# A change to a kernel

A Trainium2 kernel in Tile. Each change is traced through the code before it is run; then its result is given, and at the end why.

## The inputs

From the reference program:

~~~python
D_MODEL = 1024
BATCH = 1
SEQ = 256
DEPTH = 1
CHUNK = 64
EPS = 1e-6
GLA_HEADS = 4
GLA_DK = 128
GLA_DV = 128
GLA_LOWRANK = 16
GLA_TAU = 16.0
GLA_QK = GLA_HEADS * GLA_DK
GLA_V = GLA_HEADS * GLA_DV
SGU_GROUPS = 4
SGU_GROUP_DIM = 128
SGU_BLOCK = 128
SGU_W = SGU_GROUPS * SGU_GROUP_DIM
PEER_HEADS = 8
PEER_DKEY = 256
PEER_NKEYS = 128
PEER_TOPK = 16
PEER_EXPERTS = PEER_NKEYS * PEER_NKEYS
PEER_TOKEN_BLOCK = 128
IN_COLS = (GLA_QK, GLA_QK, GLA_V, GLA_V, GLA_LOWRANK, SGU_W, SGU_W, D_MODEL, D_MODEL)
IN_WIDTH = sum(IN_COLS)
GRID_W = 64
CTX_LEN = 256
RET_HEADS = 4
RET_DK = 256
RET_DV = 512
RET_CHUNK = 128
FOURIER_GROUPS = 4
FOURIER_DG = 256
D_FF = 2816
ROPE_BASE = 10000.0
N_MOD = 9
RET_QK = RET_HEADS * RET_DK
RET_V = RET_HEADS * RET_DV
FOURIER_W = FOURIER_GROUPS * FOURIER_DG
IN_COLS_2 = 2 * RET_QK + 2 * RET_V + FOURIER_W + 2 * D_MODEL
_drawn_inputs = setup_inputs
def setup_inputs(seed=0):
    out = dict(first_inputs(seed))
    for name, value in second_inputs(seed + 1).items():
        if name != "x":
            out[name + "_2"] = value
    return out
def setup_inputs(seed=0):
    import zlib
    import numpy as np
    out = dict(_drawn_inputs(seed))
    spreads = {}
    factors = {'gla_norm_g': 3.865,
     'sgu_ln_g': 6.014,
     'sgu_ln_b': 6.093,
     'sgu_b': 3.85,
     'final_g': 2.771,
     'c_ctx_2': 3.789,
     'b_ada_2': 3.154,
     'norm_ffn1_2': 8.0,
     'norm_mix_2': 8.0,
     'ret_gn_w_2': 25.823,
     'norm_ffn2_2': 31.095,
     'norm_final_2': 8.103}
    for name, (base, spread) in spreads.items():
        noise = np.random.default_rng([zlib.crc32(name.encode()), seed]).standard_normal(out[name].shape)
        drawn = base * np.exp(spread * noise) if base else spread * noise
        out[name] = __import__('jax').numpy.asarray(drawn.astype(out[name].dtype))
    for name, factor in factors.items():
        out[name] = (out[name] * factor).astype(out[name].dtype)
    return out
~~~

## The kernel

This version passes the check below. Parts that the changes do not touch are left out, as marked.

~~~python
from contextlib import ExitStack
import numpy as np
import concourse.bacc as _bacc
import concourse.bass as bass
import concourse.tile as _tile
from concourse import mybir
from concourse._compat import with_exitstack
from concourse.bass_utils import run_bass_kernel_spmd as _run
F32 = mybir.dt.float32
F32R = mybir.dt.float32r
F16 = mybir.dt.float16
U16 = mybir.dt.uint16
# ... lines 13 to 16 left out
P = 128
T = 256
D = 1024
KD = D // P
EPS = 1e-6
NEG = -3.0e38
NFF = 22
GSCALE = 16384.0
RAW = 3
# ... lines 26 to 32 stand in the diff
VOFF = {}
_o = 0
for _n, _w in VEC:
    VOFF[_n] = _o
    _o += _w
NVEC = _o
ROW = [("sgu_ln_g", 512), ("sgu_ln_b", 512), ("sgu_b", 512), ("decay", 8)]
class Emit:
    def __init__(self, nc, raw, split, ahead_raw, ahead_split):
# ... lines 42 to 44 left out
        self.late, self.soon = [], []
    def later(self, fn, n=0):
        self.late.append([n, fn])
    def late_now(self, fn):
        fn()
    def now(self):
        fs, self.soon = self.soon, []
# ... lines 52 to 58 left out
    def flush(self):
# ... lines 60 to 63 left out
    def run(self, items, begin=None):
        nc = self.nc
        units = [a for it in items if it[0] == "w" for a in (it[1] if isinstance(it[1], list) else [it[1]])]
        rows = [it[1] for it in items if it[0] == "r"]
        raws, splits, rowt = {}, {}, {}
        nd = ns = up = nr = ur = 0
        def fetch():
# ... lines 71 to 79 left out
            while ns < len(units) and ns < min(up + self.ahead_split, nd):
                r = raws.pop(ns)
# ... lines 82 to 89 left out
        for kind, ap, fn in items:
# ... lines 91 to 93 left out
            elif kind == "r":
                fn(rowt.pop(ur))
                ur += 1
            elif isinstance(ap, list):
                fn([splits.pop(up + n) for n in range(len(ap))])
# ... lines 99 to 102 left out
            else:
                fn(*splits.pop(up))
# ... lines 105 to 119 left out
def merge(main, fill, first=0, every=1.0):
    out, k, acc = [], 0, 0.0
    n = 0
    for it in main:
        out.append(it)
        if it[0] == "e":
            continue
        n += 1
        if n <= first:
            continue
        acc += every
        while acc >= 1.0 and k < len(fill):
            out.append(fill[k])
# ... lines 133 to 135 left out
def over(a, at, last, b):
    at = {n: list(x) for n, x in at.items()}
    total, done = sum(c for c, _ in b), 0.0
    for c, x in b:
        done += c
        at.setdefault(min(last, int(last * done / total)), []).extend(x)
    out = []
    for i, it in enumerate(a):
        out += at.pop(i, []) + [it]
    assert not at, at.keys()
    return out
def spread(a, b):
    out, j = [], 0
    for i, it in enumerate(a):
# ... lines 150 to 153 left out
        out.append(it)
    return out
@with_exitstack
def body(ctx, tc, I, out):
    nc = tc.nc
    act, dve, pe, pool = nc.scalar, nc.vector, nc.tensor, nc.gpsimd
    const = ctx.enter_context(tc.tile_pool(name="const", bufs=1))
    rawp = ctx.enter_context(tc.tile_pool(name="rawp", bufs=RAW))
    splp = ctx.enter_context(tc.tile_pool(name="splp", bufs=3))
    npool = ctx.enter_context(tc.tile_pool(name="npool", bufs=1))
    psA = ctx.enter_context(tc.tile_pool(name="psA", bufs=4, space=PSUM))
    psB = ctx.enter_context(tc.tile_pool(name="psB", bufs=4, space=PSUM))
    ctx.enter_context(tc.manual_schedule())
    em = Emit(nc, rawp, splp, RAW, 3)
# ... lines 168 to 177 left out
        act.activation(out=dummy, in_=one, func=func)
    vec = const.tile([P, NVEC], F32, name="vec")
    modx = const.tile([P, 72], F32, name="modx")
    modc = const.tile([P, 40], F32, name="modc")
    def V(name):
        w = dict(VEC)[name]
        return vec[:, VOFF[name]:VOFF[name] + w]
    Sx = ExitStack()
# ... lines 186 to 192 stand in the diff
        pe.matmul(o, whi, xlo, start=False, stop=False)
        pe.matmul(o, wlo, xhi, start=False, stop=stop)
    NSCR = {"pa": 6, "pb": 3, "pd": 4}
    def scr(wk, shape=(P, 512)):
        return wk.tile(list(shape), F32, name="scr", tag="scr", bufs=NSCR[wk.name])
    def ones_sum(qs, bank=bankB):
        ps = bank()
        for j, q in enumerate(qs):
# ... lines 201 to 206 left out
    def rstd_of(ps, n, width, wk):
        r = scr(wk)[:, :width]
        act.activation(out=r, in_=ps[:, :width], func=AF.Sqrt, bias=eps[:, 0:1], scale=1.0 / n)
        r2 = scr(wk)[:, :width]
        dve.reciprocal(out=r2, in_=r)
        return r2
    def parts(x, gain, y, wk, ready=None, pairs=range(4)):
        qs = []
        def his(*ps):
            for p in ps or pairs:
                for d in (2 * p + 1, 2 * p):
                    if ready is not None:
                        ready(d)
                    act.activation(out=y[0][:, d, 0:T], in_=x[:, d, :], func=AF.Identity, scale=gain[:, d:d + 1])
# ... lines 221 to 225 left out
        def squares():
            for p in pairs:
                qs.append(scr(wk))
                act.activation(out=qs[-1], in_=x[:, 2 * p:2 * p + 2, :].rearrange("p a t -> p (a t)"), func=AF.Square)
        return his, lows, squares, qs
    def parts_of(x, gain, y, wk, ready, then=None):
        his, lows, squares, qs = parts(x, gain, y, wk, ready)
# ... lines 233 to 248 left out
    def late_norm(x, r, gain, n, of, when, shift=None, lag=1):
        def f(d):
            hi, lo = n()
            t = of(d)
# ... lines 253 to 266 left out
    def shift_parts(c0, y):
        sh = modx[:, c0:c0 + 8].unsqueeze(2).to_broadcast([P, KD, 2])
        act.copy(y[0][:, :, T:T + 2], sh)
        dve.tensor_tensor(out=y[1][:, :, T:T + 2], in0=sh, in1=y[0][:, :, T:T + 2], op=ALU.subtract)
    def root(ps, scale=1.0 / D, bias=None):
        r = npool.tile([P, T], F32, name="rr", tag="rr", bufs=1)
        act.activation(out=r, in_=ps[:, :T], func=AF.Sqrt, bias=(eps if bias is None else bias)[:, 0:1], scale=scale)
# ... lines 274 to 287 left out
        lo = pl.tile([P, KD, full], F32R, name=tag + "lo", tag=tag + "lo")
# ... lines 289 to 294 left out
    def split_half(src, hi, lo):
        act.activation(out=hi, in_=src, func=AF.Copy, scale=0.5)
        dve.scalar_tensor_tensor(out=lo, in0=src, scalar=0.5, in1=hi, op0=ALU.mult, op1=ALU.subtract)
    def chunks(o, hi, lo, x, width, order=range(KD)):
# ... lines 299 to 302 left out
    def fm(ap, x, evac, bank=bankB):
        def fn(hi, lo):
            ps = bank()
            chunks(ps[:, :T], hi, lo, x(), T)
            em.later(lambda: evac(ps))
        return ("w", ap, fn)
    def tm(aps, xs, evac, bank):
        box = {}
        items = []
        for u in range(4):
            def fn(hi, lo, u=u):
                if u == 0:
                    box["ps"] = [[bank() for _ in range(2)] for _ in xs]
                for kk in range(2):
                    k = 2 * u + kk
                    sl = slice(kk * 512, kk * 512 + 512)
                    for i, x in enumerate(xs):
                        xh, xl = x()
                        for t in range(2):
                            ts = slice(t * P, t * P + P)
                            o = box["ps"][i][t]
                            pe.matmul(o, xh[:, k, ts], hi[:, sl], start=k == 0, stop=False)
                            pe.matmul(o, xh[:, k, ts], lo[:, sl], start=False, stop=False)
                            pe.matmul(o, xl[:, k, ts], hi[:, sl], start=False, stop=k == KD - 1)
                if u == 3:
                    for i in range(len(xs)):
                        for t in range(2):
                            em.later(lambda i=i, t=t: evac(i, t, box["ps"][i][t]))
            items.append(("w", aps[u], fn))
        return items
    class Acc:
        def __init__(self, bank=bankA):
            self.b, self.bank = None, bank
        def step(self, hi, lo, xh, xl, first, last):
            if first:
                self.b = [self.bank() for _ in range(4)]
            for d in range(KD):
                sl = slice(d * P, d * P + P)
                o = self.b[d // 2][:, (d % 2) * T:(d % 2) * T + T]
                mm3(o, hi[:, sl], lo[:, sl], xh, xl, first and d % 2 == 0, last and d % 2 == 1)
# ... lines 343 to 355 left out
    def ffn(w13, w2, y, nx, wk, done, rest, early, ctx=None, mc=None):
        acc = Acc()
        hold = {}
        items = []
        def gate_c(j):
            ps = hold.pop(("c", j))
# ... lines 362 to 365 left out
        def gate(j):
            pa_, pb_ = hold.pop(("ps", j, 0)), hold.pop(("ps", j, 1))
            both = ctx is not None and j >= early
            if j < early:
# ... lines 370 to 398 left out
        def bank(j, half):
            if ctx is None:
                return bankA() if j == 2 else bankB()
            return bankA() if j == half == 1 else bankB()
        def up0(sp):
            if ctx is not None:
                c = hold["c", 0] = bankB()
                for n, (hi, lo) in enumerate(sp):
# ... lines 407 to 412 left out
        def up(j, half):
            def fn(hi, lo):
                ps = hold["ps", j, half] = bank(j, half)
                if j >= early:
                    w = T if ctx is None else 2 * T
                    chunks(ps[:, :w], hi, lo, nx(), w)
                else:
                    if ctx is not None:
                        if half == 1:
                            hold["c", j] = bankA()
                        chunks(hold["c", j][:, half * T:half * T + T], hi, lo, ctx(), T)
                    chunks(ps[:, :T + 2], hi, lo, y(), T + 2)
                if half == 0:
                    if j < early and ctx is not None:
# ... lines 427 to 429 left out
        def down(j):
            def fn(hi, lo):
                mh, ml = hold.pop(("m", j))
                acc.step(hi, lo, mh, ml, j == 0, j == NFF - 1)
                f = hold.pop(("low", j + 2), None)
                if f is not None and ctx is None and j + 2 == NFF - 1:
                    em.soon.append(f)
                elif f is not None:
# ... lines 438 to 445 left out
        for j in range(1, NFF):
            items.append(("w", w13[NFF + j], up(j, 1)))
            items.append(("w", w13[j], up(j, 0)))
            if ctx is not None and j > 1:
                items.append(("w", w2[j - 2], down(j - 2)))
            elif 2 < j < NFF - 1:
                for n in (0, 1) if j == 3 else (j - 2,):
                    items.append(("w", w2[n], down(n)))
        for n in range(NFF - 2 if ctx is not None else NFF - 3, NFF):
            items.append(("w", w2[n], down(n)))
# ... lines 456 to 459 left out
    pa = A.enter_context(tc.tile_pool(name="pa", bufs=1))
    hst = A.enter_context(tc.tile_pool(name="hst0", bufs=1))
    x0 = hst.tile([P, KD, T], F32, name="x0")
    nc.sync.dma_start(out=x0[:, 0:4, :], in_=I["x"][:, 0:4, :])
    act.dma_start(out=vec, in_=I["vec"])
# ... lines 465 to 470 left out
    def load_cs(queue, *ns):
        for n in ns or range(2):
            queue.dma_start(out=K["cs"][n], in_=I["cc"][n].partition_broadcast(P))
    def silu_cs():
# ... lines 475 to 480 left out
    iota = state.tile([P, P, 4], F16, name="iota")
    pool.iota(iota, pattern=[[1, P], [0, 4]], base=0, channel_multiplier=0, allow_small_or_imprecise_dtypes=True)
# ... lines 483 to 486 left out
    starts = state.tile([P, 16], F16, name="starts")
    dve.memset(starts[:, 0:1], 0.0)
    pool.iota(starts[:, 1:4], pattern=[[8, 3]], base=16, channel_multiplier=0, allow_small_or_imprecise_dtypes=True)
    pool.iota(starts[:, 4:8], pattern=[[4, 4]], base=40, channel_multiplier=0, allow_small_or_imprecise_dtypes=True)
    pool.iota(starts[:, 8:16], pattern=[[1, 8]], base=56, channel_multiplier=0, allow_small_or_imprecise_dtypes=True)
# ... lines 492 to 502 left out
    pool.dma_start(out=wgu, in_=I["wgu"])
# ... lines 504 to 506 left out
    def load_rest():
        for nm in rows:
            nc.sync.dma_start(out=rows[nm], in_=I[nm].partition_broadcast(P))
        nc.sync.dma_start(out=wsT, in_=I["wsT"])
        for n in range(2):
            nc.sync.dma_start(out=kT[n], in_=I[("k1", "k2")[n]])
    n1 = npair(npool, "n")
    def begin(fetch):
        his, lows, squares, S["q"] = parts(x0, V("norm1_g"), Y1(), pa)
        em.ahead_raw, em.ahead_split = 1, 0
        fetch()
        nc.sync.dma_start(out=x0[:, 4:8, :], in_=I["x"][:, 4:8, :])
        em.ahead_raw = RAW
# ... lines 520 to 525 left out
        em.ahead_split = 3
        em.later(lambda: (squares(), qsum(S["q"])))
        em.later(norm1, 2)
    def norm1():
        S["r"] = root(ones_sum(S["q"][:1], bankA))
        dve.reciprocal(out=S["r"], in_=S["r"])
        late_norm(x0, S["r"], V("norm1_g"), lambda: n1, lambda d: scr(pa)[:, :T], [0, 0, 1, 1, 2, 2, 3, 3])
# ... lines 533 to 535 left out
    pool.dma_start(out=dr, in_=I["decay"].partition_broadcast(P))
# ... lines 537 to 571 left out
    def ev_act(dst, func, scale=1.0):
        def f(j):
            def g(ps):
                act.activation(out=dst[:, j, :], in_=ps[:, :T], func=func, scale=scale)
# ... lines 576 to 581 left out
    def gla_z():
# ... lines 583 to 585 left out
        def exps():
            m, a = [], []
            for t in range(2):
                m.append(scr(pa))
                dve.tensor_scalar(out=m[t], in0=b[t], scalar1=0.0, scalar2=None, op0=ALU.min)
                a.append(scr(pa))
# ... lines 592 to 604 left out
    def gla_k(t):
        def f():
            ps = bankB()
            pe.matmul(ps, maskL, la[:, t, :], start=True, stop=True)
            def g():
                e = scr(pa)
# ... lines 611 to 615 left out
        ps = bankB()
# ... lines 617 to 640 left out
    def gla_o(p):
        def f():
# ... lines 643 to 649 left out
            sq = scr(pa)
# ... lines 651 to 656 left out
    def gla_n():
        ps = bankB()
# ... lines 659 to 662 left out
        def g():
            r = pa.tile([P, 8], F32, name="gr")
            act.activation(out=r, in_=ps[:, 0:8], func=AF.Sqrt, bias=eps[:, 0:1], scale=1.0 / 128)
            sgu_sd()
            table(AF.Gelu_apprx_tanh)
# ... lines 668 to 670 left out
    def gla_r(p):
        def f():
            dg = scr(pa, (P, 4, P))
# ... lines 674 to 676 left out
            def g():
                S["gb", p] = bankA()
                pe.matmul(S["gb", p], ones, dg.rearrange("p n t -> p (n t)"), start=True, stop=True)
            em.later(g, 1)
        return ("e", None, f)
    def gla_y(p):
        def f():
            o, r = S["go", p][0], S["gb", p]
# ... lines 685 to 705 left out
    def sgu_ln(t):
        def f():
            mv, sd = S["mv", t], S["sd", t]
            dve.reciprocal(out=sd[:, 1:2], in_=sd[:, 0:1])
            n = scr(pa)
            dve.scalar_tensor_tensor(out=mv[:, 1:2], in0=mv[:, 0:1], scalar=-1.0, in1=sd[:, 1:2],
                                     op0=ALU.mult, op1=ALU.mult)
            act.activation(out=n, in_=gsv[:, t, :], func=AF.Identity, scale=sd[:, 1:2], bias=mv[:, 1:2])
# ... lines 714 to 716 left out
    def sgu_mix(p):
        def f():
# ... lines 719 to 724 left out
            def h():
                m = scr(pa, (P, 2, 2, P))
                bs = rows["sgu_b"].rearrange("p (g i) -> p g i", g=4)[:, 2 * p:2 * p + 2, :]
                dve.tensor_tensor(out=m, in0=ps.rearrange("p (g b i) -> p g b i", g=2, b=2),
                                  in1=bs.unsqueeze(2).to_broadcast([P, 2, 2, P]), op=ALU.add)
# ... lines 730 to 734 left out
    def ev_gelu_tm(i, t, ps):
        act.activation(out=gsv[:, t, :], in_=ps, func=AF.Gelu_apprx_tanh)
    w1 = I["w1"]
    evsu = ev_act(gsu, AF.Gelu_apprx_tanh)
    evga, evgb = ev_act(sga, AF.Tanh, 0.5), ev_act(sgb, AF.Tanh, 0.5)
    def first_unit(hi, lo):
        ps, (yh, yl) = bankA(), Y1()
# ... lines 742 to 754 left out
    units += tm(w1[13:17], [X1], ev_gelu_tm, bankA) + [fm(w1[17 + j], X1, evsu(j)) for j in range(4)]
    units += [fm(w1[25 + j], X1, evga(j)) for j in range(8)] + [fm(w1[33 + j], X1, evgb(j)) for j in range(8)]
    mh = pa.tile([P, KD, T], F32R, name="mh")
    ml = pa.tile([P, KD, T], F32R, name="ml")
    def branch(u, y, is_b):
        def fn(hi, lo):
# ... lines 761 to 767 left out
            ps3 = ps.rearrange("p (a t) -> p a t", a=2)
            def g():
                if is_b:
                    dve.scalar_tensor_tensor(out=sgb[:, j2, :], in0=sgb[:, j2, :], scalar=1.0, in1=ps3,
                                             op0=ALU.add, op1=ALU.mult)
                else:
                    t = scr(pa, (P, 2, T))
                    dve.scalar_tensor_tensor(out=t, in0=sga[:, j2, :], scalar=1.0, in1=ps3,
# ... lines 776 to 780 left out
    wb = [("w", I["wb"][u], branch(u, yb, True)) for u in range(4)]
    units += wb + [("w", I["wa"][u], branch(u, ya, False)) for u in range(4)]
# ... lines 783 to 795 left out
    def norm2():
        S["r"] = root(ones_sum(S["q"][:1]))
        table(AF.Gelu_apprx_tanh)
        dve.reciprocal(out=S["r"], in_=S["r"])
        hT["n2"] = npair(npool, "n")
        late_norm(hres, S["r"], V("norm2_g"), X2, lambda d: hres[:, d, :], [0, 0, 0, 0, 0, 1, 1, 1])
    units += [("w", I["wo"][k], wout(k)) for k in range(KD)]
    E = lambda f: ("e", None, f)
    def first_rows():
        em.rows(lambda n: pa.tile([P, 1024], F32, name="row", tag="row", bufs=2), 2, len(ADA_A))
    at = {3: [E(lambda: load_cs(act, 0))], 5: [E(lambda: load_cs(act, 1))], 7: [E(load_rest)], 9: [E(silu_cs)],
          10: [E(gla_z)], 12: [E(first_rows)], 15: [gla_k(1), gla_k(0)], 18: [E(gla_dec)],
          20: [E(mask_w), gla_kv(0)], 21: [gla_kv(1)], 22: [gla_kv(2)], 23: [gla_kv(3)],
          26: [E(sgu_st), gla_o(0), gla_o(1)], 29: [E(gla_n)], 30: [sgu_ln(0)], 31: [sgu_ln(1)], 33: [gla_r(0)],
          34: [sgu_mix(0), sgu_mix(1)], 37: [gla_r(1)], 39: [gla_y(0)], 42: [gla_y(1)]}
    def ada(j):
        def fn(raw):
            def dot(dst, w):
                dve.tensor_tensor_reduce(out=K["junk"] if w else raw, in0=raw, in1=K["cs"][w], scale=1.0,
# ... lines 815 to 821 left out
        return ("r", I["ada"][j], fn)
    adas = [ada(j) for j in range(72)]
    items = []
    for n, u in enumerate(units):
        items += at.get(n, []) + [u]
        if n in ADA_A:
            items.append(adas[ADA_A.index(n)])
    B = {}
    Bx = ExitStack()
    Gx = ExitStack()
    i1T = state.tile([P, T], F16, name="i1T")
    i2T = state.tile([P, T], F16, name="i2T")
    ghT = state.tile([P, T], F16, name="ghT")
    glT = state.tile([P, T], F16, name="glT")
    def X2():
# ... lines 837 to 846 stand in the diff
                B["v", s_, t] = pb.tile([P, 8, 16], F32, name=f"v{s_}{t}")
                B["i", s_, t] = pb.tile([P, 8, 16], U16, name=f"i{s_}{t}")
        for t in range(2):
            B["vals", t] = pb.tile([P, 8, 16], F32, name=f"vals{t}")
            B["ci", t] = pb.tile([P, 8, 16], U16, name=f"ci{t}")
    def ctx_norm(name, c0, x, qs, n):
        st = {}
        def a():
# ... lines 855 to 858 left out
            for j, q in enumerate(st["q"]):
# ... lines 860 to 873 left out
    def score(j):
        def f():
            q = B.pop(("qc", j))
# ... lines 877 to 882 left out
            em.soon.append(g)
# ... lines 884 to 901 left out
    def cand(t):
        def f():
            c = B["p"].tile([P, 8, 64], F32, name="cand", tag="cand", bufs=1)
            for a0, na, nb, c0 in SEG:
                dve.tensor_tensor(
                    out=c[:, :, c0:c0 + na * nb].rearrange("p h (a b) -> p h a b", a=na),
                    in0=B["v", 0, t][:, :, a0:a0 + na].unsqueeze(3).to_broadcast([P, 8, na, nb]),
                    in1=B["v", 1, t][:, :, 0:nb].unsqueeze(2).to_broadcast([P, 8, na, nb]), op=ALU.add)
# ... lines 910 to 915 left out
    def pick(t, s_):
        def a():
            pb = B["p"]
            ci = B["ci", t].rearrange("p h k -> p (h k)")
            pos = pb.tile([P, P], F16, name="ppos", tag="ppos", bufs=1)
            key = pb.tile([P, 8, 16], F16, name="pkey", tag="pkey", bufs=1)
            dve.tensor_copy(key, B["i", s_, t])
            if s_ == 0:
                dve.tensor_copy(pos, ci)
                st = pb.tile([P, 8, 16], F16, name="pstep", tag="pstep", bufs=1)
# ... lines 926 to 928 left out
            else:
                u = [pb.tile([P, P], U16, name=f"pu{n}", tag=f"pu{n}", bufs=1) for n in range(2)]
# ... lines 931 to 938 left out
        def b():
            pos, key = B["eq"]
            eq = B["p"].tile([P, P, 16], F16, name="peq", tag="peq", bufs=1)
            dve.tensor_tensor(out=eq, in0=pos.unsqueeze(2).to_broadcast([P, P, 16]),
                              in1=(starts if s_ == 0 else iota[:, 0:16, 0]).unsqueeze(1).to_broadcast([P, P, 16]),
                              op=ALU.is_ge if s_ == 0 else ALU.is_equal)
            B["eq"] = (eq, key)
        def c():
            eq, key = B["eq"]
            eq4 = eq.rearrange("p (h k) a -> p h k a", h=8)
            dve.tensor_tensor(out=eq4, in0=eq4, in1=key.unsqueeze(2).to_broadcast([P, 8, 16, 16]), op=ALU.mult)
# ... lines 950 to 954 left out
    def gates(t):
        def a():
            pb = B["p"]
            v = B["vals", t]
            B["ge"] = pb.tile([P, 4, P], F32, name="ge", tag="cand", bufs=1)
            e = B["ge"][:, 0, :].rearrange("p (h k) -> p h k", h=8)
            dve.tensor_tensor(out=e, in0=v, in1=v[:, :, 0:1].to_broadcast([P, 8, 16]), op=ALU.subtract)
            act.activation(out=e, in_=e, func=AF.Exp)
            B["e"] = e
        def b():
            pb, e = B["p"], B["e"]
            sm = pb.tile([P, 8], F32, name="gs", tag="gs", bufs=1)
            dve.tensor_reduce(out=sm, in_=e, axis=AX.X, op=ALU.add)
            rc = pb.tile([P, 8], F32, name="gr", tag="gr", bufs=1)
            dve.reciprocal(out=rc, in_=sm)
            dve.tensor_scalar(out=rc, in0=rc, scalar1=GSCALE, scalar2=None, op0=ALU.mult)
            dve.tensor_tensor(out=e, in0=e, in1=rc.unsqueeze(2).to_broadcast([P, 8, 16]), op=ALU.mult)
            e2 = e.rearrange("p h k -> p (h k)")
            h16 = pb.tile([P, P], F16, name="gh16", tag="gh16", bufs=1)
# ... lines 974 to 979 left out
        def c():
            h32, l32 = B["hl"]
            ps = bankB()
            for n, src in enumerate((B["x", 0, t], B["x", 1, t], h32, l32)):
                pe.matmul(ps[:, n * P:n * P + P], src, ident, start=True, stop=True)
            def g():
                for n, dst in enumerate((i1T, i2T, ghT, glT)):
                    dve.tensor_copy(dst[:, t * P:t * P + P], ps[:, n * P:n * P + P])
# ... lines 988 to 1039 stand in the diff
            B["q4"] = B["p"].tile([P, 4, T], F32, name="q4", tag="peq", bufs=1)
        for n in ns:
            q = B["q4"][:, 2 * n:2 * n + 2, :] if n < 2 else scr(B["p"], (P, 2, T))
            dve.tensor_tensor(out=q, in0=S["qb"][n].rearrange("p (a t) -> p a t", a=2),
                              in1=S["r"].unsqueeze(1).to_broadcast([P, 2, T]), op=ALU.mult)
            for a, j in enumerate(QB[n]):
                B["qc", j] = q[:, a, :]
    QB = [(0, 2), (1, 3), (4, 5), (6, 7), (8, 9)]
    S["qb"] = []
    def q_bank(n):
        if n == len(S["qb"]):
            S["qb"].append(bankA() if n < 4 else bankB())
        return S["qb"][n]
    def first_units(sp):
        ps = [q_bank(n) for n in range(2)]
        mm3s([p[:, :T] for p in ps], sp, *Y1(), T)
        em.later(norm2, 1)
    def early_q(j):
        n, a = [(n, js.index(j)) for n, js in enumerate(QB) if j in js][0]
# ... lines 1059 to 1065 stand in the diff
        n = min(j - 1, sc + (3 if j > NQ else 0))
        items += [score(i) for i in range(sc, n)]
        sc = n
        if j > NQ and j % 2 == 0:
            items.append(topk(0, (j - NQ) // 2 - 1))
        items.append(fm(I["wq"][j], X2, ev_qc(j)))
    assert sc == 14, sc
    tk = [(2.1, [topk(0, 2)]), (2.1, [topk(0, 3)]), (2.1, [topk(0, 4)]), (2.1, [topk(0, 5)]), (2.1, [topk(0, 6)]), (6.0, []), (2.1, [topk(0, 7)])]
    for t in range(2):
        tk += [(2.1, [topk(t, hh)]) for hh in range(8 if t else 0)]
# ... lines 1076 to 1105 stand in the diff
        K["junk"] = flat(part(24, 4))
    def load_ctx(n):
        pool.dma_start(out=part(40 + 4 * n, 4), in_=I["ctx"][:, 4 * n:4 * n + 4, :])
    def load_rows():
        em.rows(lambda n: flat(part(28 + 4 * (n % 3), 4)), 2, ADA_C)
    accp = Acc()
    def ready(b, a):
        ah, al = apair()
# ... lines 1114 to 1136 stand in the diff
    E_ = {}
    Ex = ExitStack()
    def open_pd():
        Gx.close()
        Sx.close()
        pd = Ex.enter_context(tc.tile_pool(name="pd", bufs=1))
        E_["p"] = pd
        E_["x"] = pd.tile([P, KD, T], F32, name="x")
        h1 = pd.tile([P, KD, T], F32, name="h1")
# ... lines 1146 to 1152 left out
        dve.tensor_copy(E_["w"], w.unsqueeze(2).to_broadcast([P, KD, P]))
# ... lines 1154 to 1167 left out
    def rest_c():
        pd, x, h1, qs, fg = E_["p"], E_["x"], E_["h1"], E_["q"], V("final_g")
        ps = bankA()
# ... lines 1171 to 1178 left out
        em.later(silu_cs, 2)
        def add(a, b):
            dve.tensor_tensor(out=qs[a], in0=qs[a], in1=qs[b], op=ALU.add)
        def sum_x():
            s1 = ones_sum(qs[:1])
            E_["r1"] = scr(pd)[:, :T]
            act.activation(out=E_["r1"], in_=s1[:, :T], func=AF.Sqrt, bias=eps[:, 0:1], scale=1.0 / D)
            table(AF.Silu)
        def x_c(d):
            dve.scalar_tensor_tensor(out=x[:, d, :], in0=h1[:, d, :], scalar=fg[:, d:d + 1], in1=E_["r1"],
                                     op0=ALU.mult, op1=ALU.mult)
            if d < KD - 1:
                return
        steps = [lambda: add(0, 1), lambda: add(2, 3), lambda: add(0, 2), sum_x,
                 lambda: dve.reciprocal(out=E_["r1"], in_=E_["r1"])] + [lambda d=d: x_c(d) for d in range(KD)]
        for n, f in enumerate(steps):
            em.later(f, 2 * n + 8)
# ... lines 1196 to 1215 stand in the diff
                                  lambda: [flat(part(48 + 2 * j, 2)) for j in range(4)], lambda: B["n"])
    def nc_pair():
        B["n"] = npair(npool, "n")
    second = [ev(b) for b in range(64, P - 2)]
    n = len(ADA_A)
# ... lines 1221 to 1227 stand in the diff
            items += steps.pop(0)
    assert not steps
    items += [("e", None, em.flush), ("e", None, open_pd), ev(P - 2), ev(P - 1)]
    def gain_of(pl, name, c0):
        g = pl.tile([P, KD], F32, name="gain", tag="gain", bufs=3)
        dve.scalar_tensor_tensor(out=g, in0=modx[:, c0:c0 + 8], scalar=1.0, in1=V(name), op0=ALU.add, op1=ALU.mult)
        return g
    def half_gate(c0, factor):
# ... lines 1236 to 1244 left out
    def x_prep(name, c0, g0, factor, y):
        E_["hg"] = half_gate(g0, factor)
# ... lines 1247 to 1266 left out
    def open_d():
        M["p"] = Mx.enter_context(tc.tile_pool(name="pm", bufs=1))
        M["ctx"] = M["p"].tile([P, KD, T], F32, name="ctx", tag="cx", bufs=1)
        pool.dma_start(out=M["ctx"], in_=I["ctx"])
        E_["fx"] = ExitStack()
        fp = E_["fp"] = E_["fx"].enter_context(tc.tile_pool(name="pf", bufs=1))
# ... lines 1273 to 1279 left out
        load_cs(pool)
# ... lines 1281 to 1294 left out
    def f1_done(acc):
# ... lines 1296 to 1299 left out
        def squares():
            table(AF.Sqrt)
            E_["q"] = [scr(E_["p"]) for _ in range(4)]
            for j, q in enumerate(E_["q"]):
                act.activation(out=q, in_=flat(x[:, 2 * j:2 * j + 2, :]), func=AF.Square)
            x_sums(AF.Exp)
        def norm():
            E_["n"] = npair(npool, "n")
            late_norm(x, E_["r"], E_["g"], XN, lambda d: scr(E_["p"])[:, :T], range(KD), modx[:, 24:32])
# ... lines 1309 to 1312 left out
    def down_c(j):
# ... lines 1314 to 1317 left out
        return ("w", I["f2a"][j], fn)
    def XC():
        return M["nc"]
    def ctx_done():
# ... lines 1322 to 1327 left out
        a, q, b, c = ctx_norm("norm_mix_2", 24, lambda: M["ctx"], lambda: [scr(E_["p"]) for _ in range(4)], XC)
# ... lines 1329 to 1331 left out
    def open_k():
        E_["fx"].close()
        ps = Mx.enter_context(tc.tile_pool(name="psg", bufs=1))
# ... lines 1335 to 1337 left out
        pk = M["k"] = Kx.enter_context(tc.tile_pool(name="pk", bufs=1))
# ... lines 1339 to 1346 left out
        pool.dma_start(out=M["rope"], in_=I["tab"][:, 0:2 * T].rearrange("p (a t) -> p a t", a=2))
        E_["fx"] = ExitStack()
        E_["fp"] = E_["fx"].enter_context(tc.tile_pool(name="pe", bufs=1))
# ... lines 1350 to 1361 left out
    def open_r():
        E_["fx"].close()
        M["r"] = Ax.enter_context(tc.tile_pool(name="pr", bufs=1))
    def ev_gate(name, j):
        def f(ps):
            act.activation(out=M[name][:, j, :], in_=ps[:, :T], func=AF.Tanh, scale=0.5)
        return f
    def dist_x():
# ... lines 1370 to 1373 left out
        pool.iota(d, pattern=[[1, 384]], base=-128, channel_multiplier=-1, allow_small_or_imprecise_dtypes=True)
# ... lines 1375 to 1378 left out
    def dist_c():
        w = E_["fp"].tile([P, 2, 384], F32, name="dw", tag="dw", bufs=1)
        M["dw"] = w
        pool.iota(w[:, 0, :], pattern=[[1, 384]], base=128, channel_multiplier=-1,
                  allow_small_or_imprecise_dtypes=True)
        pool.iota(w[:, 1, :], pattern=[[-1, 384]], base=384, channel_multiplier=1,
                  allow_small_or_imprecise_dtypes=True)
    def powers(e, h):
        for n in range(2):
            act.activation(out=e[n], in_=M["dw"][:, n, :], func=AF.Exp, scale=lg[:, n * 4 + h:n * 4 + h + 1])
# ... lines 1389 to 1400 left out
    def qk(h, which):
        def rot(ps):
            M["ps"] = ps
        def rot2(ps1):
# ... lines 1405 to 1407 left out
            t = [scr(pd, (P, 2, T)) for _ in range(2)]
            for i in range(2):
                dve.tensor_tensor(out=t[i], in0=ps[i][:, :T].unsqueeze(1).to_broadcast([P, 2, T]), in1=rope,
                                  op=ALU.mult)
            u = scr(pd, (P, 2, T))
# ... lines 1413 to 1415 left out
        def both(n, f):
# ... lines 1417 to 1421 left out
            return ("w", I["wqk"][8 + 2 * h + n], fn)
        if which:
            return [both(0, rot), both(1, rot2)]
        return [fm(I["wqk"][2 * h], XN, rot), fm(I["wqk"][2 * h + 1], XN, rot2)]
    def ev_v(i, t, ps):
        hi, lo = M["vc" if i else "vx"]
        v = scr(E_["p"])
        sm = E_["p"].tile([P, 2], F32, name="vsum", tag="vsum", bufs=4)
        act.activation(out=v, in_=ps, func=AF.Copy, accum_out=sm[:, 0:1])
# ... lines 1431 to 1434 left out
    def gunit(h, j):
        def ev(ps):
            act.activation(out=E_["h1"][:, 4 * (h % 2) + j, :], in_=ps[:, :T], func=AF.Silu)
            if j == 3:
                table(AF.Sqrt)
        return fm(I["wg"][4 * h + j], XN, ev)
    def att_s(h):
        def f():
            sc = [M["r"].tile([P, 4, T], F32R, name=n, tag=n, bufs=1) for n in ("sch", "scl")]
            qh, ql = M["qx"]
            def weigh(p, ps):
                s = scr(E_["p"], (P, 2, T))
# ... lines 1447 to 1451 left out
            for p in range(2):
                ps = bankB()
                kh, kl = M["kc" if p else "kx"]
                for t in range(2):
                    ts = slice(t * P, t * P + P)
                    for n in range(2):
                        mm3(ps[:, t * T:t * T + T], kh[:, n, ts], kl[:, n, ts], qh[:, n, :], ql[:, n, :], n == 0, n == 1)
                em.soon.append(lambda p=p, ps=ps: weigh(p, ps))
            M["sc", h] = sc
        return ("e", None, f)
    def att_o(h):
        def f():
            sc = M.pop(("sc", h))
# ... lines 1465 to 1467 left out
            for p in range(2):
# ... lines 1469 to 1476 left out
                q = scr(pd)
# ... lines 1478 to 1484 left out
                ns.append(n)
# ... lines 1486 to 1492 left out
    def att_n(h):
        def f():
            ns, s = M.pop(("o", h))
            pd = E_["p"]
            p2 = bankB()
            pe.matmul(p2[:, :T], ones, s[:, :T], start=True, stop=False)
            pe.matmul(p2[:, :T], ones, s[:, T:], start=False, stop=True)
            def g():
                r = rstd_of(p2, 512, T, pd)
                for n in ns:
                    dve.tensor_tensor(out=n, in0=n, in1=r.unsqueeze(1).to_broadcast([P, 2, T]), op=ALU.mult)
# ... lines 1504 to 1506 left out
    def att_y(h):
        def f():
            yh, yl = M["y"][h]
            for p, n in enumerate(M.pop(("n", h))):
# ... lines 1511 to 1529 left out
    def open_four():
        Ax.close()
        Kx.close()
        po = Kx.enter_context(tc.tile_pool(name="po", bufs=1))
# ... lines 1534 to 1537 left out
        pool.dma_start(out=csl, in_=I["tab"][:, 512:1028].rearrange("p (a t) -> p a t", a=2))
        pool.dma_start(out=M["cd"], in_=I["tab"][:, 1028:1796].rearrange("p (s a t) -> p s a t", s=3, a=2))
# ... lines 1540 to 1542 left out
    def four1(g, a):
        def f():
# ... lines 1545 to 1552 left out
            em.soon.append(lambda: act.copy(q, ps[:, 0:258]))
        return ("e", None, f)
    def four2(g):
        def f():
# ... lines 1557 to 1563 left out
            o = scr(E_["p"], (P, 2, T))
# ... lines 1565 to 1729 left out
~~~

## The check

Each version is built for the chip and then run in the instruction-level simulator with its race detector on. The run must end, and the outputs must be finite and agree with the reference within bounds. A version can fail by a data race, a semaphore race, a deadlock, NaN or inf, wrong values, a read of memory that it has not written, or a refusal by the build. The simulator fills memory that was never written with NaN and refuses most reads of bytes that still belong to an earlier tile. Tile gives a tile its slot at its first write; tiles of one tag take their slots in the order in which the code first writes them, while other ready work may be reordered; a deadlock over slots is found when the kernel is built.

## Change 1, to the kernel above

~~~diff
--- before.py
+++ after.py
@@ -26,7 +26,8 @@
 WARM = 18
 ADA_A = (18, 20, 22, 24, 49)
 ADA_C = 16
-TKE, GB0, GB1 = 64, 66, 59
+TKE, GB0, GB1 = 63, 64, 58
+NE = 7
 VEC = [("norm1_g", 8), ("gla_norm_g", 4), ("norm2_g", 8), ("final_g", 8), ("b_ada_2", 72),
        ("norm_ffn1_2", 8), ("norm_mix_2", 8), ("ret_gn_w_2", 16), ("norm_ffn2_2", 8),
        ("norm_final_2", 8)]
@@ -186,7 +187,7 @@
     state = Sx.enter_context(tc.tile_pool(name="state", bufs=1))
     dram = ctx.enter_context(tc.tile_pool(name="dram", bufs=1, space=bass.MemoryType.DRAM))
     hD = dram.tile([P, KD, T], F32, name="hD")
-    uD = dram.tile([P, 64, T], F32, name="uD")
+    uD = dram.tile([P, P, T], F32, name="uD")
     ORDER = [1, 0, 3, 2, 5, 4, 7, 6]
     def mm3(o, whi, wlo, xhi, xlo, start, stop):
         pe.matmul(o, whi, xhi, start=start, stop=False)
@@ -837,10 +838,8 @@
         return hT["n2"]
     def open_b():
         A.close()
-        g0 = Gx.enter_context(tc.tile_pool(name="g0", bufs=1))
-        B["G", 0] = g0.tile([P, 64, T], F32, name="G0")
         pb = Bx.enter_context(tc.tile_pool(name="pb", bufs=1))
-        B["p"] = pb
+        B["p"] = B["pu"] = pb
         for s_ in range(2):
             for t in range(2):
                 B["s", s_, t] = pb.tile([P, 8, P], F32, name=f"s{s_}{t}", tag=f"s{s_}{t}", bufs=1)
@@ -988,52 +987,39 @@
             em.later(g)
         return [(0.5, [("e", None, a)]), (1.5, [("e", None, b)]), (2.0, []), (1.5, [("e", None, c)])]
     NG = 8
-    def gbuild(half, g):
+    def gbuild(g):
         ts = slice(g * NG, g * NG + NG)
         box = {}
         def one_hot():
-            pb = B["pg"]
-            def of(t, n):
-                return t[:, ts].rearrange("p (g t) -> p g t", g=2).unsqueeze(2).to_broadcast([P, 2, n, 4])
-            def keys(lo, n):
-                return iota[:, lo:lo + n, :].unsqueeze(1).to_broadcast([P, 2, n, 4])
-            p1 = pb.tile([P, 2, 64, 4], F16, name="p1", tag="p1", bufs=2)
-            dve.tensor_tensor(out=p1, in0=keys(half * 64, 64), in1=of(i1T, 64), op=ALU.is_equal)
+            pb = B["p"]
+            def of(t):
+                return t[:, ts].rearrange("p (g t) -> p g t", g=2).unsqueeze(2).to_broadcast([P, 2, P, 4])
+            keys = iota.unsqueeze(1).to_broadcast([P, 2, P, 4])
+            p1 = pb.tile([P, 2, P, 4], F16, name="p1", tag="p1", bufs=2)
+            dve.tensor_tensor(out=p1, in0=keys, in1=of(i1T), op=ALU.is_equal)
             p2 = pb.tile([P, 2, P, 4], F16, name="p2", tag="p2", bufs=2)
-            dve.tensor_tensor(out=p2, in0=keys(0, P), in1=of(i2T, P), op=ALU.is_equal)
-            ph = pb.tile([P, 2, 64, 4], F16, name="ph", tag="ph", bufs=2)
-            dve.tensor_tensor(out=ph, in0=p1, in1=of(ghT, 64), op=ALU.mult)
-            dve.tensor_tensor(out=p1, in0=p1, in1=of(glT, 64), op=ALU.mult)
+            dve.tensor_tensor(out=p2, in0=keys, in1=of(i2T), op=ALU.is_equal)
+            ph = pb.tile([P, 2, P, 4], F16, name="ph", tag="ph", bufs=2)
+            dve.tensor_tensor(out=ph, in0=p1, in1=of(ghT), op=ALU.mult)
+            dve.tensor_tensor(out=p1, in0=p1, in1=of(glT), op=ALU.mult)
             box["t"] = (p2, p1, ph)
-        def place():
-            p2, p1, ph = box.pop("t")
+        def place(g4):
+            p2, p1, ph = box["t"]
             ps = bankB()
-            for i in range(NG):
-                o = ps[:, i * 64:i * 64 + 64]
-                g4, t4 = i // 4, i % 4
+            for t4 in range(4):
+                o = ps[:, t4 * P:t4 * P + P]
                 pe.matmul(o, p2[:, g4, :, t4], ph[:, g4, :, t4], start=True, stop=False)
                 pe.matmul(o, p2[:, g4, :, t4], p1[:, g4, :, t4], start=False, stop=True)
-            ps3 = ps.rearrange("p (t i) -> p t i", t=NG)
-            o3 = B["G", half][:, :, ts].rearrange("p i t -> p t i")
-            if half == 0:
-                em.later(lambda: dve.scalar_tensor_tensor(out=o3, in0=ps3, scalar=1.0 / GSCALE, in1=o3,
-                                                          op0=ALU.mult, op1=ALU.mult))
-            else:
-                em.later(lambda: act.activation(out=o3, in_=ps3, func=AF.Copy, scale=1.0 / GSCALE))
-        return ("e", None, one_hot), ("e", None, place)
-    def open_pg():
-        B["pg"] = B["p"]
-    def expert_u0(b):
+            ps3 = ps.rearrange("p (t i) -> p t i", t=4)
+            t0 = g * NG + 4 * g4
+            o3 = B["G"][:, :, t0:t0 + 4].rearrange("p i t -> p t i")
+            em.later(lambda: act.activation(out=o3, in_=ps3, func=AF.Copy, scale=1.0 / GSCALE))
+        return ("e", None, one_hot), ("e", None, lambda: place(0)), ("e", None, lambda: place(1))
+    def expert_u(b):
         def ev(ps):
-            act.activation(out=B["G", 0][:, b, :], in_=ps[:, :T], func=AF.Gelu_apprx_tanh)
-        return fm(I["pu"][b], X2, ev)
-    def expert_e(b):
-        def ev(ps):
-            if b % 2 == 0:
-                B["early"] = scr(B["p"], (P, 2, T))
-            act.activation(out=B["early"][:, b % 2, :], in_=ps[:, :T], func=AF.Gelu_apprx_tanh)
-            if b % 2 == 1:
-                pool.dma_start(out=uD[:, b - 65:b - 63, :], in_=B["early"])
+            u = B["pu"].tile([P, T], F32, name="act", tag="act", bufs=2)
+            act.activation(out=u, in_=ps[:, :T], func=AF.Gelu_apprx_tanh)
+            pool.dma_start(out=uD[:, b, :], in_=u)
         return fm(I["pu"][b], X2, ev)
     def first_q(ns):
         if 0 in ns:
@@ -1059,7 +1045,7 @@
         return unit_y(I["wq"][j], Y1, lambda ps: None, lambda: q_bank(n)[:, a * T:a * T + T], T)
     NQ = 2 * len(QB)
     items += [("w", list(I["wq"][0:2]), first_units)] + [early_q(j) for j in range(2, NQ - 1)]
-    items += [("e", None, em.flush), ("e", None, open_b), ("e", None, open_pg), ("e", None, lambda: first_q(range(4)))]
+    items += [("e", None, em.flush), ("e", None, open_b), ("e", None, lambda: first_q(range(4)))]
     items += [early_q(NQ - 1), ("e", None, lambda: first_q([4]))]
     sc = 0
     for j in range(NQ, 16):
@@ -1076,30 +1062,40 @@
         tk += [(2.0, [cand(t)])] + [(1.7, [topc(t, hh)]) for hh in range(0, 8, 2)]
         ga_ = gates(t)
         tk += pick(t, 0) + ga_[:1] + pick(t, 1) + ga_[1:]
-    ub = [expert_u0(b) for b in range(64)]
+    ub = [expert_u(b) for b in range(P)]
     ub[1:1] = [score(15)]
     ub[0:0] = [score(14)]
-    ub += [expert_e(b) for b in range(64, P)]
     gb = {}
     for g in range(T // NG):
-        for n, it in enumerate(gbuild(0, g)):
-            gb.setdefault(GB0 + g * GB1 // 31 + 2 * n, []).append(it)
-    for b in range(2):
-        gb[GB0 + GB1 + 3 + b] = [E(lambda b=b: ready(b, B["G", 0][:, b, :]))]
+        for n, it in enumerate(gbuild(g)):
+            gb.setdefault(GB0 + g * GB1 // 31 + 1 + n, []).append(it)
+    gb[GB0] = [E(em.flush), E(lambda: open_g())]
+    gb.setdefault(GB0 + GB1 - 4, []).append(E(lambda: load_early(0)))
+    gb[GB0 + GB1 + 3] += [E(em.flush), E(lambda: open_e()), E(lambda: gated(0))]
+    gb[GB0 + GB1 + 4] = [E(lambda: ready1(0)), E(em.flush)]
+    gb[GB0 + GB1 + 5] = [E(lambda: ready1(1))]
     items += over(ub, gb, TKE, tk)
     C = {}
     Cgx = ExitStack()
-    def open_c():
+    def open_g():
         Bx.close()
-        g1 = Gx.enter_context(tc.tile_pool(name="g1", bufs=1))
-        B["G", 1] = g1.tile([P, 64, T], F32, name="G1")
-        B["pg"] = Cgx.enter_context(tc.tile_pool(name="pg", bufs=1))
+        g = Gx.enter_context(tc.tile_pool(name="g", bufs=1))
+        B["G"] = g.tile([P, P, T], F32, name="G")
+        B["pu"] = Gx.enter_context(tc.tile_pool(name="pu", bufs=1))
+        C["e", 0] = B["pu"].tile([P, 2, T], F32, name="early0")
+        B["p"] = Cgx.enter_context(tc.tile_pool(name="pg", bufs=1))
+    def open_e():
+        Cgx.close()
+        B["pe"] = Gx.enter_context(tc.tile_pool(name="pear", bufs=NE - 1))
+        for n in range(1, NE):
+            load_early(n)
     def part(a, n):
-        return B["G", 0][:, a:a + n, :]
+        return B["G"][:, a:a + n, :]
     def flat(t):
         return t.rearrange("p a t -> p (a t)")
     def load_early(n):
-        C["e", n] = part(2 * (n % 8), 2)
+        if n > 0:
+            C["e", n] = B["pe"].tile([P, 2, T], F32, name="early", tag="early")
         pool.dma_start(out=C["e", n], in_=uD[:, 2 * n:2 * n + 2, :])
     def open_rows():
         K["cs"] = [flat(part(16 + 4 * n, 4)) for n in range(2)]
@@ -1114,23 +1110,21 @@
         split(a, ah, al)
         C["a", b] = (ah, al)
     def ready1(b):
-        n = b // 2 - 32
+        n = b // 2
         ready(b, C["e", n][:, b % 2, :])
         if b % 2 == 0:
             em.later(lambda: gated(n + 1))
-        elif n + 8 < 32:
-            load_early(n + 8)
+        elif 0 < n and n + NE - 1 < 64:
+            load_early(n + NE - 1)
     def gated(n):
-        if n < 32:
-            dve.tensor_tensor(out=C["e", n], in0=C["e", n], in1=B["G", 1][:, 2 * n:2 * n + 2, :], op=ALU.mult)
+        if n < 64:
+            dve.tensor_tensor(out=C["e", n], in0=C["e", n], in1=part(2 * n, 2), op=ALU.mult)
     def expert_v(b):
         def fn(hi, lo):
             ah, al = C.pop(("a", b))
             accp.step(hi, lo, ah, al, b == 0, b == P - 1)
             if b == P - 1:
                 done_c()
-            elif b < 62:
-                em.soon.append(lambda: ready(b + 2, B["G", 0][:, b + 2, :]))
             elif b < P - 2:
                 em.soon.append(lambda: ready1(b + 2))
         return fn
@@ -1196,20 +1190,12 @@
     def ev(b):
         return ("w", I["pv"][b], expert_v(b))
     first = []
-    places = {}
-    for g in range(T // NG):
-        for n, it in enumerate(gbuild(1, g)):
-            places.setdefault((58 * g + 30) // 31 + 2 * n, []).append(it)
-    places[60].append(E(lambda: em.later(lambda: gated(0))))
-    loads = {36: lambda: load_early(0), 38: lambda: load_early(1), 40: lambda: load_early(2),
-             42: lambda: load_early(3), 44: lambda: load_cs(pool, 0), 46: lambda: load_cs(pool, 1), 48: lambda: load_early(4),
-             50: lambda: load_early(5), 52: lambda: load_ctx(0), 54: lambda: load_ctx(1), 55: silu_cs,
-             56: lambda: load_early(6), 58: lambda: load_early(7), 60: load_rows}
+    loads = {44: lambda: load_cs(pool, 0), 46: lambda: load_cs(pool, 1), 52: lambda: load_ctx(0),
+             54: lambda: load_ctx(1), 55: silu_cs, 60: load_rows}
     for b in range(64):
         if b == 44:
             first.append(E(open_rows))
         first += [ev(b)]
-        first += places.get(b, [])
         if b in loads:
             first.append(E(loads[b]))
     nca, ncq, ncb, ncc = ctx_norm("norm_ffn1_2", 0, lambda: part(40, 8),
@@ -1221,7 +1207,7 @@
     steps = [[a] for a in adas[n:ADA_C]] + [[("e", None, f)] for f in (
         lambda: (nc_pair(), table(AF.Sqrt), nca()), ncq, lambda: em.later(lambda: ncb(AF.Silu)),
         lambda: em.later(lambda: ncc([0, 1, 2, 3, 4, 5, 6, 7])))]
-    items += [("e", None, open_c)] + first + [("e", None, Cgx.close)]
+    items += first
     for i, u in enumerate(second):
         items.append(u)
         if i > 1 and i % 3 == 0 and steps:
~~~

### Trace

1. The diff, hunk by hunk.
   - Constants: TKE, GB0, GB1 become 63, 64, 58, and NE = 7 is added.
   - DRAM `uD` grows from 64 to 128 blocks.
   - `open_b` drops G0, and `B["pu"]` names `pb`.
   - `gbuild` loses `half`: p1, p2 and ph are [P,2,P,4] F16, with two `place` items of one bankB each, evacuated by ScalarE.
   - `expert_u` puts every block through tag "act" (2 bufs) to `uD`.
   - `open_pg` goes.
   - The schedule in `gb` gains `open_g`, `load_early(0)`, `open_e`, `gated(0)`, `ready1(0)` and `ready1(1)`.
   - Pools g, pu, pg and pear replace g0, g1 and pg; early tiles move out of G.
   - `ready1`, `gated` and `expert_v` cover all 128 blocks.
   - The second build and the load_early entries leave the expert_v loop, and `open_c` goes.

2. Positions in `over`. `ub` starts as u0..u127. The two insertions give score(14), u0, score(15), u1, ..., so index i >= 3 is u(i-2), and the last index is 129. For g=0 the items land at 65, 66, 67; for g=1 (58//31=1) at 66, 67, 68; for g=16 (928//31=29) at 94, 95, 96; for g=31 at 123, 124, 125. `gb[GB0]` = gb[64] overwrites nothing, since the lowest key is 65. `gb[125]` exists for the `+=`, and 126 and 127 are fresh keys. All are below 130, so `assert not at` holds.

3. Are i1T..glT written before one_hot reads them? The tk items are placed at min(63, ...), the last being `c` of gates(1), which queues `g` by `em.later`. Position 64 runs `em.flush`, then `open_g`, and one_hot(0) is at 65. The body of flush is left out; its role as a drain is also what the printed sequence before `open_b` uses. The copies to i1T therefore come before both the pool close and the first read.

4. Pool order. `open_g` closes Bx (pb, on top), enters g and pu on Gx, then pg on Cgx. `open_e` closes Cgx, which is the top, and enters pear on Gx. `open_pd` closes Gx, then Sx. Nesting is last in, first out. Does anything still use pb after 64? `expert_u` reads `B["pu"]` when the evacuation runs; units before 64 are flushed into pb's act tiles, later ones use pu. The store DMA that reads an act tile is a recorded access, so reuse of its bytes waits for it.

5. Does `scr` meet a pool with no NSCR entry? `B["p"]` is pg after 64, and NSCR has only pa, pb and pd. The printed users of `scr(B["p"])` are `first_q`, before the loop, and the removed expert_e; score items are at positions 0 and 2. The ctx_norm call uses `flat(part(...))`. This closes.

6. The one-hot build. `iota` is [P,P,4], and `unsqueeze(1)` broadcasts to [P,2,P,4]. `of` turns 8 tokens into [P,2,1,4] and broadcasts to the same shape. For `place(g4)`, four tokens each fill 128 columns of one 512-column F32 bank, which is exactly 2 KiB. Each token issues start=True, then start=False, before the next start.

7. Can a later start=True spoil an earlier token in that bank? The Trainium skill's PSUM page says first_mm clears the bits over the bank, not the data, and matmuls complete in program order. Token 0 is finished before token 1 clears bits, and token 1's second matmul finds its own columns set. The values are right.

8. Indices: output partitions are i2 and columns i1; `o3` is G[:, i1, t0:t0+4] viewed as p t i, with t0 = 8g+4g4. The last is 31*8+4=252, ending at 256. ScalarE reads F32 PSUM and writes F32 SBUF, both legal. The 1/GSCALE scale remains.

9. Slots of p1, p2 and ph: two per tag. At 66 one_hot(1) takes the second; place(1) of g=0 is at 67; one_hot(2) is at 68 and needs slot 0, whose last readers are already emitted. `box["t"]` belongs to its own group, so leaving it unpopped mixes nothing.

10. Could bankB's four slots lock up? Position 67 has two places between units, so u64's, two place banks and u65's may be live: four. Each evacuation is on ScalarE and needs only its own earlier matmuls plus, for u, a free act tile, which needs a store DMA already emitted. No evacuation needs a later bank. The exact draining of `later` is left out, but no printed dependency forms a cycle.

11. Is G complete before `gated`? The last place is the first entry at 125, then flush emits its evacuation, then open_e, then `gated(0)`. load_early(0) at 118 filled early0, created in open_g. So the multiply reads written bytes in both inputs.

12. Do loads read uD after its store? load_early(0..6) need blocks 0..13, stored far earlier. load_early(n+6) is issued at ready1(2n+1); the last, n=57, loads 63, blocks 126 and 127, long after u127. The skill's DMA page says queue order does not order two DMAs, only the semaphore does; both accesses are on the tile `uD`, which Tile tracks.

13. The pear ring, 6 slots, tiles 1..6. ready1(1) has n=0, so loads nothing. ready1(3) has n=1: `ready(3, ...)` splits from tile 1, then load_early(7) takes that slot after its last reader. Middle: ready1(61), n=30, loads 36. `gated(n+1)` comes at b=2n; gated(7) at ready1(12), loaded at ready1(3). Last: ready1(126) calls gated(64), which the guard skips. C["e", n] is always set before use.

14. Do the other tenants of G overwrite gates not yet consumed? open_rows at 44 uses blocks 16..27; by then gated has reached about 23, that is block 47. load_ctx at 52 and 54 fills 40..47, when gated has passed 26. load_rows at 60 uses 28..39; norms in the second half use 48..55, with b above 64. All are behind the consumed edge, and in the emitted order these are tracked as writes after reads.

15. Space. G is 128*256*4 = 131072 bytes; pu 2048+2*1024 = 4096; pg 6*2048 = 12288; pear 6*2048 = 12288, replacing pg. The new peak is 147456. The old one was two halves of 65536 plus pg of 2*(1024+2048+1024) = 8192, that is 139264. Growth is 8192 bytes. The rest is partly unseen (const, state, apair, split tiles), so the total cannot be formed; rawp, splp and npool at presumable sizes of about 54 KB leave around 11 KB of 208 KiB for const, state and apair. Nothing printed exceeds it, but it stays the open risk. The early pb phase shrinks by the 64 KiB of G0.

16. Weighing. No printed line gives an unordered access, stale read, cycle or wrong index. The riskiest new access is the reload of pear slots, closed by `ready(b, ...)` standing before `load_early(n + NE - 1)`; the gate read is closed by the flush before `gated(0)`. A refusal for space is the main remaining possibility. The forecast is a pass.

Verdict before the run: it passes the check (chance of passing: 77 in 100).

### Result

The version passed the check. It also gave the right result on a Trainium2 chip.

## Why change 1 passed

A near version read memory that it had not written, or went out of bounds:

~~~text
RuntimeError: Attempt to read data for sbuf tensor G_5359 (id: 694) accessed memory that's potentially conflicting with
  - s00_2514 (line 845, id: 319)
~~~

From that version to this one:

~~~diff
--- before.py
+++ after.py
@@ -1072,5 +1072,5 @@
     gb[GB0] = [E(em.flush), E(lambda: open_g())]
     gb.setdefault(GB0 + GB1 - 4, []).append(E(lambda: load_early(0)))
-    gb[GB0 + GB1 + 3] = [E(em.flush), E(lambda: open_e()), E(lambda: gated(0))]
+    gb[GB0 + GB1 + 3] += [E(em.flush), E(lambda: open_e()), E(lambda: gated(0))]
     gb[GB0 + GB1 + 4] = [E(lambda: ready1(0)), E(em.flush)]
     gb[GB0 + GB1 + 5] = [E(lambda: ready1(1))]
~~~

The gates are read over all 256 tokens: `gated(0)` multiplies by `part(2 * n, 2)`, so every token column of `G` must have been written. The last columns come from `place(1)` of g=31, with t0 = 31*8 + 4 = 252. Its key is `GB0 + g * GB1 // 31 + 1 + n` = 64 + 58 + 1 + 2 = 125, the same as `GB0 + GB1 + 3`. The line `gb[GB0 + GB1 + 3] += [...]` keeps that item and puts `em.flush`, `open_e` and `gated(0)` behind it, so the evacuation is emitted before the read.

The near version wrote `=` there. That replaced the list and dropped `place(1)` of the last group, leaving tokens 252 to 255 of all 128 blocks of `G` unwritten. `G` is opened after `Bx.close()`, so it can take bytes that had belonged to `pb`. The message fits: a read of `G` met memory of `s00`, a `pb` tile. The message names no reading instruction; the first such read is likely `gated(0)`. The deciding rule, that plain assignment drops an existing list, comes from the code; the refusal of bytes of an earlier tile comes from the stated check. The near version on a chip: not run.

The trace in hindsight. Step 2 decided it, with step 11: `gb[125]` exists for the `+=`, so the last place precedes the flush and `gated(0)`. Recounted, g=31 lands at 123, 124 and 125, as the trace wrote. Steps 3 and 10 rested on the left-out body of `flush` and the left-out draining of `later`, and step 15 on assumed sizes for `rawp`, `splp` and `npool`. The pass settles the doubt about space at build and the bank-slot question. It also shows that the drain before `open_g` suffices in the simulator; the separate chip run gave the right result.

To carry over. When a schedule is a dictionary of item lists keyed by computed positions, compute the last key that the loop fills and check that a later store at that key appends to the list, so that no producer is dropped before its reader.
